# A change to a kernel

A Trainium2 kernel in raw Bass. Each change is traced through the code before it is run; then its result is given, and at the end why.

## The inputs

From the reference program:

~~~python
D_MODEL = 1024
BATCH = 1
SEQ = 512
DEPTH = 1
MOBA_HEADS = 8
MOBA_HEAD_DIM = 64
MOBA_BLOCK = 256
MOBA_TOPK = 3
MOBA_Q_CHUNK = 32
GLA_HEADS = 4
GLA_DK = D_MODEL // 2 // GLA_HEADS
GLA_DV = D_MODEL // GLA_HEADS
GLA_GATE_RANK = 16
GLA_GATE_TAU = 16.0
GLA_CHUNK = 64
T5_BUCKETS = 32
T5_MAX_DIST = 128
D_FF = 4 * D_MODEL
EPS = 1e-6
MOBA_WIDTH = MOBA_HEADS * MOBA_HEAD_DIM
GLA_K_WIDTH = GLA_HEADS * GLA_DK
GLA_V_WIDTH = GLA_HEADS * GLA_DV
IN_SPLIT_SIZES = (MOBA_WIDTH, MOBA_WIDTH, MOBA_WIDTH,
                  GLA_K_WIDTH, GLA_K_WIDTH, GLA_V_WIDTH, GLA_GATE_RANK, GLA_V_WIDTH,
                  D_MODEL, D_MODEL)
IN_SPLIT_POINTS = tuple(sum(IN_SPLIT_SIZES[:i + 1]) for i in range(len(IN_SPLIT_SIZES) - 1))
D_IN = sum(IN_SPLIT_SIZES)
DEPTH_2 = 2
FOX_HEADS = 8
FOX_HEAD_DIM = 64
FOX_WIDTH = FOX_HEADS * FOX_HEAD_DIM
RET_HEADS = 4
RET_HEAD_DIM = 128
RET_WIDTH = RET_HEADS * RET_HEAD_DIM
MIX_WIDTH = FOX_WIDTH + RET_WIDTH
D_FF_2 = 4 * D_MODEL
def setup_inputs(seed=0):
    out = dict(first_inputs(seed))
    for name, value in second_inputs(seed + 1).items():
        if name != "x":
            out[name + "_2"] = value
    return out
def setup_inputs(seed=0):
    import zlib
    import numpy as np
    out = dict(_drawn_inputs(seed))
    spreads = {}
    factors = {'moba_q_norm_g': 8.0,
     'moba_k_norm_g': 8.0,
     'gla_gate_bias': 3.581,
     'gla_out_norm_g': 3.25,
     'ret_gn_g_2': 8.0}
    for name, (base, spread) in spreads.items():
        noise = np.random.default_rng([zlib.crc32(name.encode()), seed]).standard_normal(out[name].shape)
        drawn = base * np.exp(spread * noise) if base else spread * noise
        out[name] = jnp.asarray(drawn.astype(out[name].dtype))
    for name, factor in factors.items():
        out[name] = (out[name] * factor).astype(out[name].dtype)
    return out
~~~

## The kernel

This version passes the check below. Parts that the changes do not touch are left out, as marked.

~~~python
from contextlib import ExitStack
import numpy as np
import concourse.bass as bass
from concourse import mybir
F32 = mybir.dt.float32
F32R = mybir.dt.float32r
BF16 = mybir.dt.bfloat16
U32 = mybir.dt.uint32
ALU = mybir.AluOpType
ACT = mybir.ActivationFunctionType
AX = mybir.AxisListType
KB = 1024
# ... lines 13 to 15 left out
V_G1, V_G2, V_MQ, V_MK, V_GB, V_GO, V_LN1G, V_LN1B, V_LN2G, V_LN2B, V_RG, V_BF, V_T5, V_END = (
# ... lines 17 to 38 left out
def flat(ws):
    out = []
    for w in ws:
# ... lines 42 to 45 left out
        else:
            out.append(w)
# ... lines 48 to 51 left out
class Queue:
    def __init__(self, sem):
        self.sem, self.ops, self.seen = sem, [], {}
    def op(self, fn, *waits, sem=None, inc=1, signal=True):
        need = {}
        for s, v in flat(waits):
            if v > self.seen.get(s, 0):
                need[s] = max(need.get(s, 0), v)
        self.seen.update(need)
        s = (sem or self.sem) if signal else None
        if s:
            s.n += inc
        self.ops.append((list(need.items()), fn, s, inc))
        return (s, s.n) if s else None
    def run(self, eng):
        for need, fn, s, inc in self.ops:
# ... lines 68 to 70 left out
            if s:
                ins.then_inc(s.h, inc)
def build(nc, xT, w_in, gate_up, w_bm, w_bg, w_out, w_up, w_down, w_in2, w_out2, w_ff1, w_ff2,
          consts, params, out, vrev, cneg):
    ctx = ExitStack()
    with ctx:
        base = -(-nc.sbuf_base // 64) * 64
        def at(name, off_kb, shape, dt=F32):
            return nc.alloc_sbuf_tensor_at(name, shape, dt, offset=base + int(off_kb * KB))
        def sem(name):
# ... lines 81 to 86 stand in the diff
        wl = [at(f"wl{i}", 32 + 4 * i, [128, 1024], F32R) for i in range(4)]
        for i, off in enumerate((54, 62, 84)):
            wh.append(at(f"wxh{i}", 111 + off, [128, 1024], F32R))
            wl.append(at(f"wxl{i}", 115 + off, [128, 1024], F32R))
        Phi, Plo = at("Phi", 48, [128, 8, S], F32R), at("Plo", 64, [128, 8, S], F32R)
        Qhi, Qlo = at("Qhi", 80, [128, 8, S], F32R), at("Qlo", 96, [128, 8, S], F32R)
        g0 = 112
# ... lines 94 to 97 left out
        prm = at("prm", g0 + 2.5, [128, V_END])
# ... lines 99 to 103 left out
        tB = at("tB", g0 + 7, [128, S])
# ... lines 105 to 107 left out
        ident, blk = cst[:, 0:128], cst[:, 128:256]
        epsc = rcol[:, 8:9]
        eps5 = rcol[:, 9:10]
        rtok = rcol[:, 0:4]
        banks = [ctx.enter_context(nc.psum_tensor(f"ps{i}", [128, 512], F32)) for i in range(8)]
        free = [None] * 8
        def done(*queues):
            return [(q.sem, q.sem.n) for q in queues]
        slabs, pieces = [], []
        def slab(src, k0, k1, c0, c1, kind):
            v = src.rearrange("(k p) c -> p k c", p=128)[:, k0:k1, c0:c1]
            nk, ncol = k1 - k0, c1 - c0
            cuts = {"T": [(0, nk, j, min(j + 128, ncol)) for j in range(0, ncol, 128)],
                    "V": [(j, j + 2, 0, ncol) for j in range(0, nk, 2)],
                    "B": [(0, nk, j, j + 256) for j in range(0, ncol, 256)]}[kind]
            n = len(slabs)
            slabs.append([(v, nk, ncol, 0)])
            for j, c in enumerate(cuts):
                pieces.append((n, 0, c, j == len(cuts) - 1))
        def pair_cols(src, j):
            v = src.rearrange("(k p) c -> p k c", p=128)
            n = len(slabs)
            slabs.append([(v[:, :, c:c + 128], 8, 128, o) for o, c in ((0, 128 * j), (1024, 512 + 128 * j))])
            pieces.append((n, 0, (0, 8, 0, 128), False))
            pieces.append((n, 1, (0, 8, 0, 128), True))
        def cols(src, c0, c1, k0=0, k1=8):
            for c in range(c0, c1, 256):
                slab(src, k0, k1, c, min(c + 256, c1), "T")
        def values(src, c0, c1):
            for c in range(c0, c1, 512):
                for k in (0, 4):
                    slab(src, k, k + 4, c, c + 512, "V")
# ... lines 140 to 175 left out
        st_landed, st_free = {}, [None, None]
        w_tok, w_free, slot = {}, [None] * 7, {}
        state = {"slab": 0, "prep": 0, "use": 0, "bank": 0, "ahead": 3}
        ring_free = [0, 1, 2, 3]
        def load_slab():
            n = state["slab"]
# ... lines 182 to 190 stand in the diff
                ring_free.append(u)
            state["ahead"] = 6
        def narrow():
            ring_free[:] = [u for u in ring_free if u < 4]
            state["ahead"] = 3
        def release(i, t):
            w_free[slot[i]] = t
            if slot[i] < 4 or state["ahead"] > 3:
                ring_free.append(slot[i])
        def prepare():
            i = state["prep"]
            if i == len(pieces) or not ring_free:
                return
            state["prep"] += 1
            u = slot[i] = ring_free.pop(0)
            n, part, (k0, k1, c0, c1), last = pieces[i]
            _, nk, ncol, o = slabs[n][part]
            src = stage[n % 2][:, o:o + nk * ncol].rearrange("p (k c) -> p k c", k=nk)[:, k0:k1, c0:c1]
            size = (k1 - k0) * (c1 - c0)
            m = c1 - c0
            if m <= 16:
                both = wh[u][:, 0:8 * (32 + m)].rearrange("p (k c) -> p k c", k=8)
# ... lines 213 to 221 stand in the diff
            if last:
                st_free[n % 2] = [t_hi, t_lo]
                load_slab()
        def piece(ahead=None):
            i = state["use"]
            state["use"] += 1
            most = max(state["prep"] + 1 + (i + 1) % 2, i + 1)
            while state["prep"] < min(i + (ahead or state["ahead"]), len(pieces), most) and ring_free:
                prepare()
            return i, w_tok[i]
        class Act:
            def __init__(self, hi, lo):
                self.hi, self.lo, self.t, self.free = hi, lo, [None] * 8, None
        P, Q = Act(Phi, Plo), Act(Qhi, Qlo)
        def product(o, w, k, c, x, kx, first, last, *waits, tok=slice(0, S), t_x=None):
            hi, lo, t_hi, t_lo = w
            PE.op(lambda e: e.matmul(o, hi[:, k, c], x.hi[:, kx, tok], start=first, stop=False),
                  t_hi, t_x or x.t[kx], list(waits), signal=False)
            PE.op(lambda e: e.matmul(o, hi[:, k, c], x.lo[:, kx, tok], start=False, stop=False), signal=False)
            return PE.op(lambda e: e.matmul(o, lo[:, k, c], x.hi[:, kx, tok], start=False, stop=last),
                         t_lo, sem=s_wpe, signal=last)
        def next_bank():
            b = state["bank"] % 4
            state["bank"] += 1
            return b
        def gemm(x, nk, evac):
            i, w = piece()
            width = w[0].shape[2]
            for c0 in range(0, width, 128):
                m = min(128, width - c0)
                b = next_bank()
                o = banks[b][0:m, :]
                for k in range(nk):
                    t = product(o, w, k, slice(c0, c0 + m), x, k, k == 0, k == nk - 1, free[b] if k == 0 else None)
                    tick()
                free[b] = evac(o, t)
            x.free = t
            release(i, t)
        def gemm_thin(x, dst, wait):
            i, (w, _, t_hi, t_lo) = piece()
            n, b = w.shape[2], next_bank()
            m = n - 32
            for k in range(8):
                for v in (x.hi, x.lo):
                    last = k == 7 and v is x.lo
                    t = PE.op(lambda e, k=k, v=v, last=last: e.matmul(
                        banks[b][0:n, :], w[:, k, :], v[:, k, :], start=(k == 0 and v is x.hi), stop=last),
                        t_hi, t_lo, x.t[k], free[b] if k == 0 else None, sem=s_wpe, signal=last)
# ... lines 270 to 272 left out
            t = V.op(lambda e: e.tensor_copy(dst, banks[b][32:n, :]), t, wait)
            free[b] = V.op(lambda e: e.tensor_tensor(dst, dst, banks[b][0:m, :], ALU.add), t)
            return free[b]
        def gemm_pair(x, evac0, evac1, order=range(8), between=None):
            two = [(piece(), next_bank()) for _ in range(2)]
            for n, k in enumerate(order):
# ... lines 279 to 281 left out
                        release(i, t)
                        x.free = t
                        free[b] = t
                    tick()
            if between:
                between()
# ... lines 288 to 297 stand in the diff
                        o = banks[b][:, :]
                        PE.op(lambda e, k=k, kk=kk, sl=sl, o=o, hi=hi: e.matmul(o, x.hi[:, kk, sl], hi[:, k, :],
                                                                                start=(kk == 0), stop=False),
                              t_hi, x.t[kk], free[b] if kk == 0 else None, signal=False)
                        PE.op(lambda e, k=k, kk=kk, sl=sl, o=o, hi=hi: e.matmul(o, x.lo[:, kk, sl], hi[:, k, :],
                                                                                start=False, stop=False), signal=False)
                        t = PE.op(lambda e, k=k, kk=kk, sl=sl, o=o, lo=lo: e.matmul(o, x.hi[:, kk, sl], lo[:, k, :],
# ... lines 305 to 307 left out
                    if q == 3:
                        free[b] = evac(n, banks[b][:, :], t)
# ... lines 310 to 312 left out
        def step_background():
            while background:
# ... lines 315 to 320 left out
        def after_ticks(n, f):
            pending.append([n, f])
        def tick():
# ... lines 324 to 329 left out
            while pace[1] >= 1.0:
# ... lines 331 to 342 left out
        def finish_background():
            while background:
                step_background()
        def split(x, k, src, t_src, sc=None, after=None):
            hi, lo = x.hi[:, k, :], x.lo[:, k, :]
            if sc is None:
                t1 = A.op(lambda e: e.activation(hi, src, ACT.Copy), t_src, x.free, after)
                t2 = V.op(lambda e: e.tensor_tensor(lo, src, hi.bitcast(F32), ALU.subtract), t1, t_src, x.free, after)
            else:
                t1 = A.op(lambda e: e.activation(hi, src, ACT.Copy, scale=sc), t_src, x.free, after)
                t2 = V.op(lambda e: e.scalar_tensor_tensor(out=lo, in0=src, scalar=sc, in1=hi.bitcast(F32),
                                                           op0=ALU.mult, op1=ALU.subtract), t1, t_src, x.free, after)
            x.t[k] = [t1, t2]
            return [t1, t2]
        s_c = [sem(f"s_load{i}") for i in range(14)]
        xv = xT.rearrange("(k p) t -> p k t", p=128)
        def load_x(k):
# ... lines 360 to 367 stand in the diff
        c2 = V.op(lambda e: e.memset(onec[:, :], 1.0 / 1024))
        c3 = V.op(lambda e: e.memset(onev[:, :], 1.0 / 256))
        c4 = V.op(lambda e: e.memset(epsc, 1e-6))
        c5 = V.op(lambda e: e.memset(eps5, 1e-5))
        t_cst = A.op(lambda e: e.dma_start(cst[:, :], consts[:, 0:256]), sem=s_c[5], inc=16)
        cm2 = at("cm2", g0 + 73, [128, 256])
        t_cm2 = A.op(lambda e: e.dma_start(cm2[:, :], consts[:, 256:512]), sem=s_c[11], inc=16)
        oh = at("oh", g0 + 66, [33, 640])
        t_oh = A.op(lambda e: e.dma_start(oh[:, :], consts[0:33, C_OH:C_OH + 640]), sem=s_c[6], inc=16)
        gup = at("gup", g0 + 92, [16, 512])
# ... lines 378 to 390 stand in the diff
            else:
                t_acc = V.op(lambda e, k=k: e.tensor_tensor(accq[:, :], accq[:, :], sq[k % 2][:, :], ALU.add),
                             t_s, t_acc)
            sq_free[k % 2] = t_acc
        t_xread = [t_s, t_acc, P.t[7]]
        t_maskf = V.op(lambda e: e.tensor_copy(maskf[:, :], cm2[:, 128:256]), t_cm2)
        c8 = V.op(lambda e: e.tensor_copy(gmask[:, :], cm2[:, 0:128]), t_cm2)
        c9 = V.op(lambda e: e.tensor_scalar(mqs, prm[:, V_MQ:V_MQ + 1], 0.125, None, ALU.mult), t_prm)
        t_const = [c9, t_prm, t_cst]
        def rms_scale(t_acc, rb_use=None):
            t_m = PE.op(lambda e: e.matmul(banks[4][:, :], onec[:, :], accq[:, :], start=True, stop=True),
                        t_acc, free[4], t_const)
            t = A.op(lambda e: e.activation(tB[:, :], banks[4][:, :], ACT.Ln, bias=epsc), t_m, rb_free[0], t_const)
            free[4] = t
            t = A.op(lambda e: e.activation(rB[:, :], tB[:, :], ACT.Exp, scale=-0.5), t, rb_use)
            rb_free[0] = t
            t_rB[:] = [t]
        t_rB, t_rtok = [], []
        def first_scale():
# ... lines 410 to 413 left out
            t = A.op(lambda e: e.activation(rcol[:, 4:8], banks[5][:, 0:4], ACT.Ln, bias=epsc), t_m)
            free[5] = t
            t_rtok.append(A.op(lambda e: e.activation(rtok, rcol[:, 4:8], ACT.Exp, scale=-0.5), t))
        Eb = [at(f"E{i}", g0 + 10 + 2 * i, [128, S]) for i in range(2)]
        val = [at(f"val{i}", g0 + 14 + 2 * i, [128, S]) for i in range(2)]
        def pair_ring(name, off):
            return [[at(f"{name}{what}{i}", off + 2 * n + 6 * i, [128, S], F32R)
                     for n, what in enumerate(("qs", "kh", "kl"))] for i in range(2)]
        ring = [pair_ring(f"m{p}", g0 + 18 + 12 * p) for p in range(2)]
        vv = at("vv", g0 + 42, [128, 4, 8, 128], F32R)
        pS = [at(f"pS{i}", g0 + 58 + 2 * i, [128, S]) for i in range(4)]
        PT = [at(f"PT{i}", g0 + 66 + 6.5 * i, [128, 13, 128], F32R) for i in range(2)]
        ym = at("ym", g0 + 84, [128, 4, S])
        gqk = at("gqk", 80, [128, 8, S])
        gv = at("gv", 96, [128, 4, 1024])
# ... lines 429 to 437 stand in the diff
                                                         stop=True), t_l, t_oh, free[b])
                t.append(V.op(lambda e, b=b, c=c: e.tensor_copy(rev[:, c:c + 320], banks[b][:, 0:320]), t_m))
                free[b] = t[-1]
            many = bass.AP(tensor=rev[:, :].tensor, offset=0, ap=[[640, 128], [0, 8], [1, 640]])
            return G.op(lambda e: e.dma_start(vrev.rearrange("h (a b) c -> (h a) b c", b=8), many), t, sem=s_c[8], inc=16)
        s_E = [sem(f"s_E{i}") for i in range(2)]
        t_E, E_free = {}, {}
        def load_E(h, *waits):
            src = bass.AP(tensor=vrev.tensor, offset=vrev.offset + 127 + h * 128 * 640, ap=[[639, 128], [1, S]])
            t_E[h] = G.op(lambda e: e.dma_start(Eb[h % 2][:, :], src), list(waits), sem=s_E[h % 2], inc=16)
        def to_sb(dst, t_r):
            def f(o, t, dst=dst):
                return V.op(lambda e: e.tensor_tensor(dst, o, rB[0:o.shape[0], :], ALU.mult), t, t_r)
# ... lines 451 to 454 left out
        class Heads:
# ... lines 456 to 461 left out
            def room(self, j):
                if j < 2:
                    return None
                while j - 2 not in self.last_score:
                    step_background()
                return self.last_score[j - 2]
            def queries(self, j, src, t, sc, *waits):
                wait = [self.room(j), list(waits)]
                ts = []
                for h in (2 * j, 2 * j + 1):
                    qs, r, other = self.tiles(h)[0], hp(h), hp(h + 1)
                    hi, x = qs[r, :], src[r, :]
                    t1 = A.op(lambda e, hi=hi, x=x: e.activation(hi, x, ACT.Copy, scale=sc), t, wait)
                    t2 = V.op(lambda e, hi=hi, x=x, qs=qs, other=other: e.scalar_tensor_tensor(
                        out=qs[other, :], in0=x, scalar=sc, in1=hi.bitcast(F32), op0=ALU.mult, op1=ALU.subtract), t1, t)
                    self.t.setdefault(h, []).append([t1, t2])
                    ts += [t1, t2]
                return ts
            def keys(self, j, src, t, *waits):
                wait = [self.room(j), list(waits)]
                ts = []
                for h in (2 * j, 2 * j + 1):
                    _, kh, kl = self.tiles(h)
                    r, other, s = hp(h), hp(h + 1), s_dup[j % 2][h % 2]
                    hi, lo, x = kh[r, :], kl[r, :], src[r, :]
                    t1 = A.op(lambda e, hi=hi, x=x: e.activation(hi, x, ACT.Copy), t, wait)
                    t2 = V.op(lambda e, hi=hi, lo=lo, x=x: e.tensor_tensor(lo, x, hi.bitcast(F32), ALU.subtract), t1, t)
                    G.op(lambda e, hi=hi, kh=kh, other=other: e.dma_start(kh[other, :], hi), t1, wait, sem=s, inc=16)
                    t3 = G.op(lambda e, lo=lo, kl=kl, other=other: e.dma_start(kl[other, :], lo), t2, wait, sem=s, inc=16)
                    self.t.setdefault(h, []).append([t1, t2, t3])
# ... lines 492 to 494 left out
        owed = []
        def settle():
            while owed:
                owed.pop(0)()
        def qk_square(heads, m, t_in):
            v, s = val[m % 2], sq[m % 2]
# ... lines 501 to 516 stand in the diff
            t = V.op(lambda e: e.scalar_tensor_tensor(out=v[:, :], in0=v[:, :], scalar=gain, in1=s[:, :],
                                                      op0=ALU.mult, op1=ALU.mult), t)
            sq_free[m % 2] = t
            if m % 2:
                val_free[1] = heads.keys(j, v, t, t_xread)
            else:
                val_free[0] = heads.queries(j, v, t, 1.0, t_xread)
        def softmax_heads(heads, vv, t_v, bias_of, finished):
# ... lines 525 to 529 left out
            def scores(n):
# ... lines 531 to 534 left out
                bias, t_b = biases[n]
                qs, kh, kl = heads.tiles(h)
                q = qs[:, 128 * i:128 * i + 128]
                PE.op(lambda e: e.matmul(banks[sb][:, 0:w], q, kh[:, 0:w], start=True, stop=False),
                      heads.t[h], free[sb], signal=False)
                t = PE.op(lambda e: e.matmul(banks[sb][:, 0:w], q, kl[:, 0:w], start=False, stop=True))
                if n % 8 == 7:
                    heads.last_score[n // 8] = t
                t = V.op(lambda e: e.tensor_tensor_reduce(p[:, 0:w], banks[sb][:, 0:w], bias, -1.0, 3.0e38,
# ... lines 544 to 546 left out
            def exponentials(n):
# ... lines 548 to 550 left out
                t_exp[n] = A.op(lambda e: e.activation(p[:, 0:w], p[:, 0:w], ACT.Exp, bias=nm[:, c:c + 1], scale=-1.0,
# ... lines 552 to 555 left out
            def normalise(n):
                if 0 <= n < 32:
                    w, p = 128 * (n % 4 + 1), pS[n % len(pS)]
                    t_norm[n] = A.op(lambda e: e.activation(p[:, 0:w], p[:, 0:w], ACT.Copy, scale=ri[:, n:n + 1]), t_ri[n])
            def turn(n):
# ... lines 561 to 567 left out
                hi, lo = (x[:, i:4 * i + 1:3, :] for x in (hi_T, lo_T))
                src = banks[6][:, 0:w].rearrange("p (j q) -> p j q", j=i + 1)
# ... lines 570 to 573 left out
            def weigh(h):
# ... lines 575 to 581 left out
                PT_free[0] = free[7] = t
                def end():
                    free[7] = finished(h, o, t)
                owed.append(end)
            bias_for(0)
            bias_for(1)
            for n in range(-3, 32):
                while not heads.ready((n + 3) // 4):
                    yield
                normalise(n + 1)
                settle()
# ... lines 593 to 595 left out
                settle()
# ... lines 597 to 603 left out
            settle()
# ... lines 605 to 607 left out
            settle()
        def split_values(vv, b, o, t, sc, *waits):
            o8 = o.rearrange("p (h d) -> p h d", h=8)
            hi, lo = vv[:, b, :, 0:64], vv[:, b, :, 64:128]
            t1 = A.op(lambda e: e.activation(hi, o8, ACT.Copy, scale=sc), t, list(waits))
            t2 = V.op(lambda e: e.scalar_tensor_tensor(out=lo, in0=o8, scalar=sc, in1=hi.bitcast(F32),
                                                       op0=ALU.mult, op1=ALU.subtract), t1, t)
            return [t1, t2]
        def both_halves(dst, o, t, *waits):
            t1 = A.op(lambda e: e.activation(dst, o[64:128, :], ACT.Copy), t, list(waits))
            return V.op(lambda e: e.tensor_tensor(dst, o[0:64, :], dst, ALU.add), t1, t)
        pS_free, PT_free = [None] * 4, [None]
# ... lines 620 to 622 left out
        moba = Heads(ring)
        def ev_val(m):
            def ev(o, t):
                t1 = V.op(lambda e: e.tensor_tensor(val[m % 2][:, :], o, rB[:, :], ALU.mult),
                          t, t_rB, t_xread, val_free[m % 2])
                after_ticks(2, lambda: qk_square(moba, m, t1))
# ... lines 629 to 638 stand in the diff
        gemm_tok(P, ev_mv)
        ym_t = [None] * 4
        def moba_done(h, o, t):
            ym_t[h // 2] = both_halves(ym[hp(h), h // 2, :], o, t)
            return ym_t[h // 2]
        def moba_bias(h, i):
            if i == 1 and 1 <= h < 7:
                load_E(h + 1, bias_done[4 * h - 1])
            return Eb[h % 2][:, 128 * (3 - i):S], t_E[h]
        background.append(softmax_heads(moba, vv, t_mv, moba_bias, moba_done))
# ... lines 649 to 652 left out
        def ev_gqk(j):
            def ev(o, t):
                t_gqk[j] = to_sb(gqk[:, j, :], t_rB)(o, t)
                return t_gqk[j]
            return ev
        for ev in (ev_val(2), ev_val(3), ev_gqk(0), ev_gqk(1), ev_val(4), ev_val(5), ev_gqk(2), ev_gqk(3),
                   ev_gqk(4), ev_val(6), ev_val(7), ev_gqk(5), ev_gqk(6), ev_gqk(7)):
            gemm(P, 8, ev)
        t_gv = []
        for half in range(2):
            def ev_gv(b, o, t, half=half):
                t_gv.append(V.op(lambda e: e.tensor_scalar(gv[:, b, 512 * half:512 * half + 512], o, rtok[:, b:b + 1],
                                                           None, ALU.mult), t, t_rtok))
# ... lines 666 to 669 left out
        t_glow.append(V.op(lambda e: e.tensor_tensor(glow[:, :], glow[:, :], rB[0:16, :], ALU.mult), t, t_rB))
        t_moba = [ym_t, PT_free, pS_free, free[4:8]]
        go = at("go", g0 + 28, [128, 8, S])
        gm = at("gm", g0 + 44, [128, 8, S])
        on = at("on", g0 + 60, [128, 8, S])
# ... lines 675 to 684 left out
        tg1 = V.op(lambda e: e.memset(AT[:, :, :], 0.0), t_moba, t_rB, t_rtok)
        t_on = [None] * 4
        def log_sigmoid(z, bias, n, t, w_a, w_b, dst_a, dst_b):
            t1 = A.op(lambda e: e.activation(dst_a, z, ACT.Abs, bias=bias), t, w_a)
            t1 = A.op(lambda e: e.activation(dst_a, dst_a, ACT.Exp, scale=-1.0), t1)
            t1 = A.op(lambda e: e.activation(dst_a, dst_a, ACT.Ln, bias=1.0), t1)
# ... lines 691 to 693 left out
        def gla():
            last = [tg0, tg1]
            for hd in range(4):
# ... lines 697 to 699 left out
                bias = prm[:, V_GB + hd:V_GB + hd + 1]
# ... lines 701 to 737 left out
                for n in range(7):
# ... lines 739 to 745 left out
                    else:
                        t_s = V.op(lambda e, n=n, b=b: e.scalar_tensor_tensor(
# ... lines 748 to 753 left out
                for vh in range(2):
# ... lines 755 to 769 left out
                    t_l = t
# ... lines 771 to 795 left out
        for j in range(8):
            def ev(o, t, j=j):
# ... lines 798 to 800 left out
        for j in range(8):
            def ev(o, t, j=j):
# ... lines 803 to 820 left out
        background.append(spaced([lambda j=j: gate_output(j) for j in range(8)], 3))
        background.append(spaced([lambda j=j: sigmoid_of(gm, j, t_gm) for j in range(8)], 3))
        pace[0] = 1.0
        for j in range(8):
            def ev(o, t, j=j):
# ... lines 826 to 829 left out
        background.append(spaced([lambda j=j: sigmoid_of(gh, j, t_gg) for j in range(8)], 1))
        background.append(spaced([lambda j=j: split(P, j, go[:, j, :], t_go[j]) for j in range(8)], 2))
        xr = at("xr", g0 + 60, [128, 8, S])
        t_x = SP.op(lambda e: e.dma_start(xr[:, :, :], xv),
                    done(PE, V, A), sem=s_c[10], inc=16)
# ... lines 835 to 843 left out
        for j in range(8):
            def ev(o, t, j=j):
# ... lines 846 to 849 left out
            gemm(P, 8, ev)
            split(Q, j, gh[:, j, :], t_gg[j])
        t_h = [None] * 8
        t_acc = None
        for j in range(8):
            def ev(o, t, j=j):
                t_h[j] = V.op(lambda e: e.tensor_tensor(H[:, j, :], o, xr[:, j, :], ALU.add), t, t_x, Q.t[j])
                return t_h[j]
            gemm(Q, 8, ev)
            split(P, j, H[:, j, :], t_h[j], prm[:, V_G2 + j:V_G2 + j + 1])
            s = sq[j % 2]
            t_s = A.op(lambda e, j=j, s=s: e.activation(s[:, :], H[:, j, :], ACT.Square), t_h[j], sq_free[j % 2])
            if j == 0:
                t_acc = V.op(lambda e: e.tensor_copy(accq[:, :], sq[0][:, :]), t_s, done(PE))
            else:
                t_acc = V.op(lambda e, s=s: e.tensor_tensor(accq[:, :], accq[:, :], s[:, :], ALU.add), t_s, t_acc)
            sq_free[j % 2] = t_acc
        rl = [at("rl0", g0 + 28, [128, S]), at("rl1", g0 + 30, [128, S])]
        fq2 = [at("f0", g0 + 32, [128, S]), at("f1", g0 + 34, [128, S])]
        def hidden(scale_tok=None):
            t_start = done(PE, V, A)
            rl_free, f_free = [t_start, t_start], [t_start, t_start]
            def up(j, o, t):
# ... lines 873 to 881 left out
                f_free[j % 2] = split(Q, j, f[:, :], t)
                return t_r
            return up
        def ff(up, first, begun, whole):
            for g in range(4):
                for j in range(begun if g == 0 else 0, 8):
                    gemm(P, 8, lambda o, t, j=j: up(j, o, t))
                for j in range(whole if g == 3 else 8):
                    def ev(o, t, j=j, g=g):
                        if first and g == 0:
                            t_h[j] = V.op(lambda e: e.scalar_tensor_tensor(
                                out=H[:, j, :], in0=H[:, j, :], scalar=first, in1=o, op0=ALU.mult, op1=ALU.add),
                                t, t_h[j])
                        else:
                            t_h[j] = V.op(lambda e: e.tensor_tensor(H[:, j, :], H[:, j, :], o, ALU.add), t, t_h[j])
# ... lines 897 to 902 stand in the diff
        up1 = hidden(t_rB)
        widen(done(PE, V, A))
        gemm_pair(P, lambda o, t: up1(0, o, t), lambda o, t: up1(1, o, t), between=lambda: rms_scale(t_acc, done(V)))
        for j in ff(up1, None, 2, 6):
            split(P, j, H[:, j, :], t_h[j])
        for j in (6, 7):
            def ev(o, t, j=j):
                t_h[j] = V.op(lambda e: e.tensor_tensor(H[:, j, :], H[:, j, :], o, ALU.add), t, t_h[j])
                return t_h[j]
            gemm(Q, 8, ev)
# ... lines 913 to 920 left out
        class Norm:
# ... lines 922 to 925 left out
            def tile(self, j):
# ... lines 927 to 931 left out
                if j == 1:
                    background.append(spaced([self.centre], 3))
# ... lines 934 to 936 left out
            def centre(self):
                t = PE.op(lambda e: e.matmul(banks[4][:, :], onec[:, :], accq[:, :], start=True, stop=True),
                          self.acc, free[4])
                self.t_c = free[4] = A.op(lambda e: e.activation(cB[:, :], banks[4][:, :], ACT.Copy, scale=4.0),
                                          t, self.start)
                self.acc = [self.acc, t]
            def deviate(self, k, sl):
# ... lines 944 to 950 left out
                t = A.op(lambda e: e.activation(s[:, sl], d8[:, k, sl], ACT.Square), t, sq_free[k % 2])
                self.d[k] = [self.d[k], t]
                self.pending.append((k, sl, s, t))
# ... lines 954 to 965 left out
        class Half:
# ... lines 967 to 981 left out
            def scale(self):
# ... lines 983 to 987 left out
                t = A.op(lambda e: e.activation(tB[:, sl], qB[:, sl], ACT.Ln, bias=eps5), t, rb_free[0])
                self.r = A.op(lambda e: e.activation(rB[:, sl], tB[:, sl], ACT.Exp, scale=-0.5), t, n.start)
            def times(self, *ks):
                sl = self.sl
                for k in ks:
                    t = V.op(lambda e, k=k: e.tensor_tensor(d8[:, k, sl], d8[:, k, sl], rB[:, sl], ALU.mult),
                             self.r, self.y[k])
                    g, b = (prm[:, v + k:v + k + 1] for v in (self.vg, self.vb))
                    self.fin[k] = A.op(lambda e, k=k, g=g, b=b: e.activation(H[:, k, sl], d8[:, k, sl], ACT.Identity,
                                                                             bias=b, scale=g), t)
                    if self.keep:
                        self.sub[k] = A.op(lambda e, k=k: e.activation(P.hi[:, k, sl], H[:, k, sl], ACT.Copy),
                                           self.fin[k], P.free)
            def lows(self, *ks):
                sl = self.sl
                for k in ks if self.keep else ():
                    t = V.op(lambda e, k=k: e.tensor_tensor(P.lo[:, k, sl], H[:, k, sl], P.hi[:, k, sl].bitcast(F32),
                                                            ALU.subtract), self.sub[k])
                    self.sub[k] = [self.sub[k], t]
        def last_three(norm, scale, vg, vb, nxt, out_half=None, last_wide=False):
            tail = [piece(1) for _ in range(3)]
            low = [next_bank() for _ in range(3)]
            high = [next_bank(), 6, 7]
            A_, B_ = (Half(norm, sl, vg, vb, nxt is not None) for sl in halves)
            def part(p, hf, ks, then=True):
                sl, (i, w), b = halves[hf], tail[p], (low, high)[hf][p]
                for k in ks:
                    t = product(banks[b][:, sl], w, k, slice(0, 128), Q, k, k == 0, k == 7, free[b], tok=sl)
                if ks[-1] != 7:
                    return
                j = 5 + p
                if scale:
                    t1 = V.op(lambda e: e.scalar_tensor_tensor(out=H[:, j, sl], in0=H[:, j, sl], scalar=scale,
                                                               in1=banks[b][:, sl], op0=ALU.mult, op1=ALU.add),
                              t, t_h[j])
                else:
                    t1 = V.op(lambda e: e.tensor_tensor(H[:, j, sl], H[:, j, sl], banks[b][:, sl], ALU.add),
                              t, t_h[j])
                t_h[j] = [t_h[j], t1]
                free[b] = t1
                if hf:
                    Q.free = t
                    release(i, t)
                norm.late(j, sl)
            part(0, 0, range(8))
            part(1, 0, range(8))
            while nxt and state["prep"] < state["use"] + 3:
                prepare()
            if last_wide:
# ... lines 1037 to 1049 stand in the diff
            for k in range(2, 5):
                A_.times(k)
                A_.lows(k - 1)
            part(2, 1, range(8))
            norm.add()
            if nxt:
                two = [(piece(1), next_bank()) for _ in range(3)]
            def head(half, ks):
                for k in ks if nxt else ():
                    for (i, w), b in two:
                        t = product(banks[b][:, half.sl], w, k, slice(0, 128), P, k, k == 0, k == 7, free[b],
                                    tok=half.sl, t_x=half.sub[k])
                        if k == 7 and half is B_:
# ... lines 1063 to 1081 stand in the diff
            B_.times(0)
            for k in range(1, 8):
                B_.times(k)
                B_.lows(k - 1)
                if nxt is None:
# ... lines 1087 to 1093 stand in the diff
                P.t[k] = [A_.sub.get(k), B_.sub.get(k)]
            rb_free[0] = B_.r
            sq_free[:] = [norm.acc2, norm.acc2]
            if nxt:
                t = head(B_, range(8))
                for (_, b), ev in zip(two, nxt):
                    free[b] = ev(banks[b][:, :], t)
        fring = [pair_ring("f0", g0 + 54), pair_ring("f1", g0 + 28)]
        fvv = at("x_fvv", g0 + 66, [128, 4, 8, 128], F32R)
        pS = [at(f"x_pS{i}", g0 + 12 + 2 * i, [128, S]) for i in range(2)] + [rB, tB]
# ... lines 1104 to 1121 left out
        parked = bass.AP(tensor=vrev.tensor, offset=vrev.offset, ap=[[S, 128], [128 * S, 8], [1, S]])
        def decay(h):
            return dec[:, h - 1, :] if h else accq[:, :]
        for L in range(2):
# ... lines 1126 to 1133 left out
            if L == 0:
                gemm_pair(P, ev_fq(0), ev_fk(0))
                gemm(P, 8, ev_fq(1))
# ... lines 1137 to 1139 left out
            gemm(P, 8, ev_fk(1))
            t_park = SP.op(lambda e: e.dma_start(parked, H[:, :, :]), t_h, sem=s_l[4], inc=16)
            t_tab = SP.op(lambda e: e.dma_start(tab[:, :, :], consts[:, C_COS:C_COS + 1024].rearrange(
                "p (a t) -> p a t", a=2)), Q.free, sem=s_l[0], inc=16)
            t_dec0 = SP.op(lambda e: e.dma_start(accq[:, :], consts[:, C_DEC:C_DEC + S]), done(PE, V), sem=s_l[3], inc=16)
# ... lines 1145 to 1153 left out
            t_cn = G.op(lambda e, L=L: e.dma_start(cneg[L], lsb), t1, sem=s_l[1], inc=16)
# ... lines 1155 to 1169 left out
            def load_cb(h, L=L):
                src = cneg[L][h:h + 1, :]
                t_Cb[h] = G.op(lambda e: e.dma_start(Cb[h % 2][:, :], bass.AP(
                    tensor=src.tensor, offset=src.offset, ap=[[0, 128], [1, S]])),
                    t_cn, cb_read[h - 2] if h >= 2 else t_park, sem=s_cb[h % 2], inc=16)
# ... lines 1175 to 1206 left out
            def ev_r(j):
                def ev(o, t):
# ... lines 1209 to 1234 left out
            t_back = SP.op(lambda e: e.dma_start(H[:, :, :], parked), t_fox, r_free, sem=s_l[4], inc=16)
            t_h[:] = [t_back] * 8
            t_dec = [t_dec0] + 3 * [SP.op(lambda e: e.dma_start(dec[:, :, :], consts[:, C_DEC + S:C_DEC + 4 * S].rearrange(
                "p (a t) -> p a t", a=3)), t_fox, sem=s_l[2], inc=16)]
# ... lines 1239 to 1249 left out
            def retention():
                it_free, norm = t_fox, iter(())
                for h in range(4):
# ... lines 1253 to 1274 left out
                    t_o = A.op(lambda e, h=h: e.activation(yr[:, h, :], banks[6][:, :], ACT.Copy), t, t_fox)
# ... lines 1276 to 1281 left out
            background.append(retention())
            pace[0] = 0.62
            t_rg, gated = [None] * 4, []
            def gate():
                for j in range(4):
                    if j not in gated and t_y[j] and t_rg[j]:
                        gated.append(j)
                        t_y[j] = V.op(lambda e, j=j: e.tensor_tensor(yr[:, j, :], yr[:, j, :], rg[:, j, :], ALU.mult),
                                      t_y[j], t_rg[j])
            for j in range(4):
                def ev(o, t, j=j):
                    t_rg[j] = A.op(lambda e: e.activation(rg[:, j, :], o, ACT.Copy), t, t_fox)
                    return t_rg[j]
                gemm(P, 8, ev)
# ... lines 1296 to 1301 left out
            t_s = [V.op(lambda e, j=j: e.tensor_tensor(sg[:, j, :], sg[:, j, :], yr[:, j, :], ALU.mult), t_s[j], t_y[j])
                   for j in range(4)]
            for j in range(4):
                split(Q, 4 + j, sg[:, j, :], t_s[j], after=t_ret)
            A.op(lambda e: e.preload_act_table_set("natural_log_exp_and_others"), signal=False)
            def ev_out(j):
                def ev(o, t):
                    t_h[j] = V.op(lambda e: e.scalar_tensor_tensor(out=H[:, j, :], in0=H[:, j, :], scalar=alpha, in1=o,
                                                                   op0=ALU.mult, op1=ALU.add), t, t_h[j])
                    return t_h[j]
                return ev
            widen(done(PE, V, A))
            gemm_pair(Q, ev_out(0), ev_out(1))
            sq_free[:] = [done(PE, V), done(PE, V)]
            norm = Norm()
# ... lines 1317 to 1322 stand in the diff
            last_three(norm, alpha, V_LN1G + 8 * L, V_LN1B + 8 * L,
                       [lambda o, t, j=j: up(j, o, t) for j in range(3)])
            norm = None
            for j in ff(up, alpha, 3, 5):
                if norm is None:
                    sq_free[:] = [done(PE, V), done(PE, V)]
# ... lines 1329 to 1332 left out
        def out_half(hf, fin, k=None):
            ks = (0, 4) if k is None else (k - 1,) if k % 2 else ()
            n = 4 if k is None else 2
            for k0 in ks:
                SP.op(lambda e, k0=k0: e.dma_start(ov[:, k0:k0 + n, halves[hf]], H[:, k0:k0 + n, halves[hf]]),
                      [fin[j] for j in range(k0, k0 + n)], sem=s_out, inc=16)
        last_three(norm, None, V_LN2G + 8, V_LN2B + 8, None, out_half)
        assert state["use"] == len(pieces)
        block = ctx.enter_context(nc.Block())
        @block.sync
        def _(e):
            SP.run(e)
# ... lines 1345 to 1357 left out
def kernel(**inputs):
# ... lines 1359 to 1365 left out
    prm = _np.zeros((128, V_END), _np.float32)
    prm[:, V_G1:V_G1 + 8] = column(a["norm1_g"][0])
    prm[:, V_G2:V_G2 + 8] = column(a["norm2_g"][0])
    for at, name in ((V_MQ, "moba_q_norm_g"), (V_MK, "moba_k_norm_g")):
        prm[0:64, at] = a[name][0]
        prm[64:128, at] = a[name][0]
    prm[:, V_GB:V_GB + 4] = column(a["gla_gate_bias"][0])
    prm[:, V_GO:V_GO + 2] = column(a["gla_out_norm_g"][0])
    for at, name in ((V_LN1G, "ln1_g_2"), (V_LN1B, "ln1_b_2"), (V_LN2G, "ln2_g_2"), (V_LN2B, "ln2_b_2")):
# ... lines 1375 to 1390 left out
    vrev = nc.dram_tensor("vrev", (8, 128, 640), _mybir.dt.float32, kind="Internal").ap()
    cneg = nc.dram_tensor("cneg", (2, 8, 512), _mybir.dt.float32, kind="Internal").ap()
# ... lines 1393 to 1397 left out
~~~

## The check

Each version is built for the chip and then run in the instruction-level simulator with its race detector on. The run must end, and the outputs must be finite and agree with the reference within bounds. A version can fail by a data race, a semaphore race, a deadlock, NaN or inf, wrong values, a read of memory that it has not written, or a refusal by the build. The simulator fills memory that was never written with NaN and refuses most reads of bytes that still belong to an earlier tile.

## Change 1, to the kernel above

~~~diff
--- before.py
+++ after.py
@@ -81,6 +81,7 @@
             return Sem(ctx.enter_context(nc.semaphore(name)))
         PE, V, A, G, SP = (Queue(sem(n)) for n in ("s_pe", "s_dve", "s_act", "s_pool", "s_sp"))
         s_st = [sem(f"s_stage{i}") for i in range(2)]
+        s_first = sem("s_first")
         s_whi, s_wlo, s_wpe = sem("s_whi"), sem("s_wlo"), sem("s_wpe")
         stage = [at(f"stage{i}", 8 * i, [128, 2048]) for i in range(2)]
         wh = [at(f"wh{i}", 16 + 4 * i, [128, 1024], F32R) for i in range(4)]
@@ -182,9 +183,12 @@
             if n == len(slabs):
                 return
             state["slab"] += 1
-            for v, nk, ncol, o in slabs[n]:
+            for part, (v, nk, ncol, o) in enumerate(slabs[n]):
+                if n == 0 and part:
+                    t_x.append(load_x(0))
                 dst = stage[n % 2][:, o:o + nk * ncol].rearrange("p (k c) -> p k c", k=nk)
-                st_landed[n] = SP.op(lambda e, dst=dst, v=v: e.dma_start(dst, v), st_free[n % 2], sem=s_st[n % 2], inc=16)
+                st_landed[n, part] = SP.op(lambda e, dst=dst, v=v: e.dma_start(dst, v), st_free[n % 2],
+                                           sem=s_first if n == 0 and part else s_st[n % 2], inc=16)
         def widen(t):
             for u in (4, 5, 6):
                 w_free[u] = t
@@ -213,9 +217,9 @@
                 hi, lo = both[:, :, 0:m], both[:, :, 32:32 + m]
             else:
                 hi, lo = (w[u][:, 0:size].rearrange("p (k c) -> p k c", k=k1 - k0) for w in (wh, wl))
-            t_hi = A.op(lambda e: e.activation(hi, src, ACT.Copy), st_landed[n], w_free[u], sem=s_whi)
+            t_hi = A.op(lambda e: e.activation(hi, src, ACT.Copy), st_landed[n, part], w_free[u], sem=s_whi)
             t_lo = V.op(lambda e: e.tensor_tensor(lo, src, hi.bitcast(F32), ALU.subtract),
-                          st_landed[n], t_hi, w_free[u], sem=s_wlo)
+                          st_landed[n, part], t_hi, w_free[u], sem=s_wlo)
             if m <= 16:
                 t_lo = [t_lo, V.op(lambda e: e.memset(both[:, :, m:32].bitcast(F32), 0.0), w_free[u], sem=s_wlo)]
             w_tok[i] = (both if m <= 16 else hi, lo, t_hi, t_lo)
@@ -288,10 +292,11 @@
             for ((i, w), b), evac in zip(two, (evac0, evac1)):
                 free[b] = evac(banks[b][:, :], free[b])
         def gemm_tok(x, evac):
+            first = state["bank"]
             for q in range(4):
                 i, (hi, lo, t_hi, t_lo) = piece()
                 for n in range(4):
-                    b = (state["bank"] + n) % 4
+                    b = (first + n) % 4
                     for k in range(2):
                         kk = 2 * q + k
                         sl = slice(128 * n, 128 * n + 128)
@@ -360,8 +365,8 @@
             return SP.op(lambda e: e.dma_start(H[:, 2 * k:2 * k + 2, :], xv[:, 2 * k:2 * k + 2, :]),
                          sem=s_c[k], inc=16)
         t_prm = A.op(lambda e: e.dma_start(prm[:, :], params), sem=s_c[4], inc=16)
+        t_x = []
         load_slab()
-        t_x = [load_x(0)]
         t_x += [load_x(k) for k in (1, 2, 3)]
         load_slab()
         c1 = V.op(lambda e: e.memset(ones[:, :], 1.0))
@@ -378,13 +383,17 @@
         t_gup = A.op(lambda e: e.dma_start(gup[:, :], gate_up), sem=s_c[7], inc=16)
         A.op(lambda e: e.preload_act_table_set("natural_log_exp_and_others"), signal=False)
         prepare()
-        prepare()
         mqs = rcol[:, 10:11]
         sq = [at("sq0", g0 + 80, [128, S]), at("sq1", g0 + 82, [128, S])]
         sq_free, rb_free = [None, None], [None]
+        lhs = at("t5col", g0 + 72, [33, 128])
+        t5 = bass.AP(tensor=prm[:, :].tensor, offset=V_T5, ap=[[V_END, 33], [1, 8], [0, 16]])
+        t_l = V.op(lambda e: e.tensor_copy(lhs[:, :].rearrange("p (h c) -> p h c", h=8), t5), t_prm)
         t_acc = None
         for k in range(8):
             split(P, k, H[:, k, :], [t_x[k // 2], t_prm], prm[:, V_G1 + k:V_G1 + k + 1])
+            if k == 0:
+                prepare()
             t_s = A.op(lambda e, k=k: e.activation(sq[k % 2][:, :], H[:, k, :], ACT.Square), t_x[k // 2], sq_free[k % 2])
             if k == 0:
                 t_acc = V.op(lambda e: e.tensor_copy(accq[:, :], sq[0][:, :]), t_s, done(PE))
@@ -429,9 +438,6 @@
         nm, sm, ri = stat[:, 0:32], stat[:, 32:64], stat[:, 64:96]
         def t5_bias():
             rev = at("rev", g0 + 69, [128, 640])
-            lhs = at("t5col", g0 + 72, [33, 128])
-            t5 = bass.AP(tensor=prm[:, :].tensor, offset=V_T5, ap=[[V_END, 33], [1, 8], [0, 16]])
-            t_l = V.op(lambda e: e.tensor_copy(lhs[:, :].rearrange("p (h c) -> p h c", h=8), t5), t_prm)
             t = []
             for b, c in ((6, 0), (7, 320)):
                 t_m = PE.op(lambda e, b=b, c=c: e.matmul(banks[b][:, 0:320], lhs[:, :], oh[:, c:c + 320], start=True,
@@ -501,16 +507,18 @@
             t = A.op(lambda e: e.activation(s[:, :], v[:, :], ACT.Square), t_in, sq_free[m % 2])
             after_ticks(7, lambda: qk_mean(heads, m, t))
         def qk_mean(heads, m, t):
-            settle()
             s = sq[m % 2]
-            t = PE.op(lambda e: e.matmul(banks[7][:, :], blk, s[:, :], start=True, stop=True), t, free[7], t_const)
-            sq_free[m % 2] = free[7] = t
-            owed.append(lambda: qk_scale(heads, m, t))
+            if m < 2:
+                settle()
+            b = 7 if m < 2 else next_bank()
+            t = PE.op(lambda e: e.matmul(banks[b][:, :], blk, s[:, :], start=True, stop=True), t, free[b], t_const)
+            sq_free[m % 2] = free[b] = t
+            owed.append(lambda: qk_scale(heads, m, t, b))
             after_ticks(2, settle)
-        def qk_scale(heads, m, t):
+        def qk_scale(heads, m, t, b):
             j, v, s = m // 2, val[m % 2], sq[m % 2]
-            t = A.op(lambda e: e.activation(tB[:, :], banks[7][:, :], ACT.Ln, bias=epsc), t, rb_free[0])
-            free[7] = t
+            t = A.op(lambda e: e.activation(tB[:, :], banks[b][:, :], ACT.Ln, bias=epsc), t, rb_free[0])
+            free[b] = t
             t = A.op(lambda e: e.activation(s[:, :], tB[:, :], ACT.Exp, scale=-0.5), t)
             rb_free[0] = t
             gain = prm[:, V_MK:V_MK + 1] if m % 2 else mqs
@@ -629,10 +637,12 @@
                 return t1
             return ev
         gemm_pair(P, ev_val(0), ev_val(1), between=first_scale)
-        t_vrev = t5_bias()
-        PT_free[0] = [t_vrev, c8, t_maskf]
-        load_E(0, t_vrev, t_xread, t_rB, t_rtok)
-        load_E(1)
+        def first_biases():
+            t_vrev = t5_bias()
+            PT_free[0] = [t_vrev, c8, t_maskf]
+            load_E(0, t_vrev, t_xread, t_rB, t_rtok)
+            load_E(1)
+        after_ticks(4, first_biases)
         def ev_mv(b, o, t):
             t_mv[b] = split_values(vv, b, o, t, rtok[:, b:b + 1], t_rtok)
             return t_mv[b]
@@ -897,6 +907,8 @@
                         return t_h[j]
                     if g == 3 and j == 0 and whole == 6:
                         narrow()
+                    if g == 3 and whole == 5 and j == 4:
+                        prepare()
                     gemm(Q, 8, ev)
                     if g == 3:
                         yield j
@@ -1037,13 +1049,13 @@
                 narrow()
             part(2, 0, range(8))
             norm.add()
-            part(0, 1, range(3))
+            part(0, 1, range(5))
             A_.mean()
             A_.minus(0, 1, 2, 3)
-            part(0, 1, (3, 4))
+            part(0, 1, (5, 6))
             A_.scale()
             A_.minus(4, 5, 6, 7)
-            part(0, 1, (5, 6, 7))
+            part(0, 1, (7,))
             A_.times(0, 1)
             A_.lows(0)
             part(1, 1, range(8))
@@ -1063,19 +1075,21 @@
                             P.free = t
                             release(i, t)
                 return t if nxt else None
-            head(A_, (0, 1))
+            head(A_, (0, 1, 2))
             B_.mean()
             A_.times(5)
             A_.lows(4)
             B_.minus(0, 1)
-            head(A_, (2, 3))
+            head(A_, (3, 4))
             B_.scale()
             A_.times(6)
             A_.lows(5)
             B_.minus(2, 3, 4)
             A_.times(7)
             A_.lows(6, 7)
-            head(A_, (4, 5, 6, 7))
+            if nxt:
+                prepare()
+            head(A_, (5, 6, 7))
             if not nxt:
                 out_half(0, A_.fin)
             B_.minus(5, 6, 7)
@@ -1087,7 +1101,6 @@
                     out_half(1, B_.fin, k)
             B_.lows(7)
             if nxt:
-                prepare()
                 prepare()
             for k in range(8):
                 t_h[k] = [A_.fin[k], B_.fin[k]]
@@ -1317,6 +1330,8 @@
             norm.tile(0)
             norm.tile(1)
             for j in range(2, 5):
+                if j == 4:
+                    prepare()
                 gemm(Q, 8, ev_out(j))
                 norm.tile(j)
             up = hidden()
~~~

### Trace

1. Hunks in order.
- `s_first`: one new semaphore.
- `load_slab`: enumerates parts. Slab 0 issues `load_x(0)` between its parts. Tokens become `st_landed[n, part]`. Only slab 0's part 1 uses `s_first`.
- `prepare`: A and V wait on the part's own token.
- `gemm_tok`: bank base frozen in `first`.
- `t_x = []` precedes the first `load_slab()`.
- Second `prepare()` moves into the split loop; `t5col` (33x128, g0+72) is written earlier.
- `qk_mean`/`qk_scale`: bank 7 for m<2, otherwise `next_bank()`.
- `first_biases` is deferred by 4 ticks.
- Extra `prepare()` calls in `ff`, `last_three` and the `ev_out` loop; k ranges of `part` and `head` regrouped.

2. Slab 0, by hand. Part 0 increments `s_st[0]` to 16, and its token is (s_st[0], 16). `load_x(0)` goes out on `s_c[0]`. Part 1 increments `s_first` to 16. Each of the two waits has one DMA on its own semaphore. `load_x`, `xv`, `s_c` and `t_x` all exist before the first `load_slab()`. `t_x` then receives loads 1, 2, 3, so `t_x[k // 2]` still names the right pair of rows. The later `t_x = SP.op(...)` is harmless, because `n == 0` never recurs. Slab 0 closes.

3. Slabs with n > 0 and two parts. `sem=s_first if n == 0 and part else s_st[n % 2]` puts both parts on one semaphore. With the counter at v, part 0 gets the token v+16 and part 1 gets v+32. Formerly `st_landed[n]` was overwritten in the loop, so both prepares waited for v+32. Now the part 0 prepare has `st_landed[n, part]` = v+16 on both A and V.

4. Is anything ordering part 1 after part 0? Both SP operations carry only `st_free[n % 2]`, already met for the second once the first has gone. SP issues them back to back with no wait on v+16 between them. The Trainium skill's DMA page says completion is not FIFO per issuing engine. It also says that when two DMAs in flight share a semaphore, a wait for the first one's count can be filled by the second one's engine completions. So v+16 can be reached with, for example, 12 increments from part 0 and 4 from part 1 while some of part 0's bytes are still stale.

5. Do such slabs exist beyond slab 0? The calls are in left-out lines 140 to 175. Printed evidence: `pair_cols(src, j)` takes columns `128 * j` and `512 + 128 * j`, and has a parameter `j`. The later call order is `ev_val(2), ev_val(3)`, then `ev_val(4), ev_val(5)`, then `ev_val(6), ev_val(7)`. `qk_square`'s even m goes to queries and odd m to keys, whose columns are 512 apart in the input weights. A contiguous `slab` of kind "T" cannot yield query j followed by key j as adjacent pieces, unless it is cut to 128 columns. The second model's `ev_fq(0), ev_fk(0)` and `ev_fq(1)`, `ev_fk(1)` have the same pattern. The guard `n == 0 and part` also separates slab 0 from other slabs that have a part 1. Their existence is thus strongly indicated, though not printed.

6. Could another wait cover it? The part 0 piece is prepared before the part 1 piece, since `pieces` appends part 0 first. `Queue.op` keeps only a wait larger than the one seen, and v+16 is new to A at that point. V waits v+16 as well as `t_hi`, which rests on the same A wait. Nothing on the path waits for v+32 before part 0 is read. The suspicion stands: a wait that different increments can meet.

7. `st_free[n % 2] = [t_hi, t_lo]` is set only at the last part. A and V run in order and signal cumulative counts on `s_whi` and `s_wlo`, so the last part's tokens cover part 0's reads. Closes.

8. Early `t5col`. It occupies g0+72 to 72.5; `oh` ends at 68.5, `cm2` starts at 73, `rev` is 69 to 71.5. The read of `prm` waits `t_prm`. PT0 (66 to 72.5) overlaps it, and `PT_free[0]` is still set from `t_vrev`, which follows the matmuls reading `lhs`. Closes.

9. `first_biases` at 4 ticks against `background.append(softmax_heads(...))` after `gemm_tok`. `t_E[0]` and `PT_free[0]` must be set first. The tick body and lines 310 to 312 are left out; freezing `first` implies callbacks can run inside `gemm_tok`. The bank 7 use in `qk_mean` for m<2 falls at 2+7 ticks, after the bias matmuls, and waits `free[7]`. No failure shown.

10. `next_bank()` in `qk_mean`, m>=2. A `gemm` runs 8 ticks and takes one bank. `qk_scale` follows 2 ticks later through `settle`, so four further bank allocations cannot occur first. `free[b]` becomes the Ln token before the bank returns. After `ev_val(7)` three gemms give 24 ticks, against the 11 needed, before `gemm_tok` takes all four banks. `val[0]` of m=2 is next written by `ev_val(4)`, four gemms later. Closes.

11. Extra `prepare()` calls. `prepare` returns when `not ring_free`, and a slot it pops carries `w_free[u]` from an already emitted release. No instruction waits on one emitted later in a cycle. Closes.

12. Regrouped heads. `head(A_, (0, 1, 2))` needs `sub[2]` with its low part: the loop `A_.times(k); A_.lows(k - 1)` for k = 2..4 gives lows 1, 2, 3. `head(A_, (3, 4))` follows `A_.lows(4)`. `head(A_, (5, 6, 7))` follows `A_.lows(5)` and `A_.lows(6, 7)`. `part(0, 1, ...)` still covers 0..7 once in 5+2+1. Closes.

13. Weighing. The one open fault is the part 0 wait at v+16 on a semaphore shared with part 1's DMA in flight. It depends on later pair slabs in left-out lines, which the call order strongly implies. It would be met at the first such slab after slab 0, as a semaphore race before any stale value is visible. The forecast is a semaphore race; the remaining doubt is that those slab calls are unseen.

Verdict before the run: it fails with a semaphore race (chance of passing: 27 in 100).

### Result

The version failed with a semaphore race.

~~~text
SemaphoreRace: Activation (I-1254) waits for semaphore $106 s_stage1 >= 32, which can be met by SP (I-192) (incremented it to 32) and also by SP (I-193) (incremented it to 48): on hardware the wait may pass after either.
~~~

## Trying a fix

Step 4 found this fault: on `s_stage1`, Activation I-1254 waits for part 0's 32, while adjacent SP I-192 and I-193 raise the count to 32 and 48. The repair needs a second-part semaphore for each stage buffer, keeping the separate part waits the change introduced.

~~~diff
--- before.py
+++ after.py
@@ -82,5 +82,5 @@
         PE, V, A, G, SP = (Queue(sem(n)) for n in ("s_pe", "s_dve", "s_act", "s_pool", "s_sp"))
         s_st = [sem(f"s_stage{i}") for i in range(2)]
-        s_first = sem("s_first")
+        s_second = [sem(f"s_second{i}") for i in range(2)]
         s_whi, s_wlo, s_wpe = sem("s_whi"), sem("s_wlo"), sem("s_wpe")
         stage = [at(f"stage{i}", 8 * i, [128, 2048]) for i in range(2)]
@@ -189,5 +189,5 @@
                 dst = stage[n % 2][:, o:o + nk * ncol].rearrange("p (k c) -> p k c", k=nk)
                 st_landed[n, part] = SP.op(lambda e, dst=dst, v=v: e.dma_start(dst, v), st_free[n % 2],
-                                           sem=s_first if n == 0 and part else s_st[n % 2], inc=16)
+                                           sem=(s_second if part else s_st)[n % 2], inc=16)
         def widen(t):
             for u in (4, 5, 6):
~~~

Each part now counts on its own semaphore. The next slab in that stage buffer waits `st_free`, the last part's `t_hi` and `t_lo`, which follow every wait on both semaphores, so its increments come after them. One more semaphore is spent, a small risk. A fault in the left-out tick lines, in `first_biases` or the bank rotation, may have been hidden by this race; the traced orders there held. Chance of passing: 82 in 100.

The patched version passed the check.

The run confirms that the race is gone and that no other fault shows under the check; the patched version was not run on a chip. The patch cures the fault and adds no wait, at the price of one more semaphore. The word "needs" in the try is too strong even where the separate part waits are kept: SP could instead wait for part 0's count before it issues part 1. Having part 0 wait for the last part's count would also remove the race, but would give up the separate waits.

## Why change 1 failed

The deciding rule is in the message and on the Trainium skill's DMA page: two DMAs in flight that share a semaphore can fill each other's count. The page reports stale data from this on trn2, so a run of the failing version on the chip could read stale data too; not run here. Before the change, the wait for the last part's count protected these lines, since it needs every increment of both DMAs.

The trace in hindsight. The forecast was right, for the real cause. Steps 3 and 4 decided it, and both hold. Step 1 is inexact on a point that decided nothing: in `last_three` the `prepare()` before `head(A_, (5, 6, 7))` is not an extra call, but one of the two later calls moved earlier.

Step 5 rested on left-out slab calls. The result settles that doubt in substance: a slab after slab 0 does issue two DMAs on one stage semaphore. Step 9 stayed open on the left-out tick body. The patched version keeps the deferral of `first_biases` and passed, so the check found no fault there.

To carry over. When a change replaces one completion token for several DMAs by a token per DMA, check that each DMA in flight has its own semaphore, that a later DMA on the same semaphore is ordered after the earlier one's count or after the wait for it, or that every reader still waits for the last count.
